# A change to a kernel

A Trainium2 kernel in raw Bass. Each change is traced through the code before it is run; then its result is given, and at the end why.

## The inputs

From the reference program:

~~~python
D_MODEL = 1024
BATCH = 1
SEQ = 512
DEPTH = 1
D_MIX = D_MODEL
D_ATTN = D_MIX // 2
D_CONV = D_MIX - D_ATTN
N_HEADS = 8
HEAD_DIM = D_ATTN // N_HEADS
CONV_WIDTH = 3
MOBA_BLOCK = 256
MOBA_TOPK = 3
Q_CHUNK = 64
ROPE_THETA = 10000.0
EPS = 1e-6
NEG = -1e30
kernel_name = "hymba_moba_shortconv_adaln_block"
_drawn_inputs = setup_inputs
def setup_inputs(seed: int = 0) -> dict:
    key = jax.random.key(seed)
    ks = jax.random.split(key, 13)
    d_in_cols = 4 * D_ATTN + 4 * D_CONV
    x = jax.random.normal(ks[0], (BATCH, SEQ, D_MODEL), jnp.float32)
    c = jax.random.normal(ks[1], (BATCH, D_MODEL), jnp.float32)
    offsets = jax.random.randint(ks[2], (BATCH, 1), 0, 1024, dtype=jnp.int32)
    positions = jnp.arange(SEQ, dtype=jnp.int32)[None, :] + offsets
    w_ada = jax.random.normal(ks[3], (D_MODEL, 3 * D_MODEL), jnp.float32) * (0.5 * D_MODEL ** -0.5)
    b_ada = 0.01 * jax.random.normal(ks[4], (3 * D_MODEL,), jnp.float32)
    g_norm = 1.0 + 0.02 * jax.random.normal(ks[5], (D_MODEL,), jnp.float32)
    w_in = jax.random.normal(ks[6], (D_MODEL, d_in_cols), jnp.float32) * D_MODEL ** -0.5
    w_conv = jax.random.normal(ks[7], (CONV_WIDTH, D_CONV), jnp.float32) * CONV_WIDTH ** -0.5
    g_attn_out = 1.0 + 0.02 * jax.random.normal(ks[8], (D_ATTN,), jnp.float32)
    g_conv_out = 1.0 + 0.02 * jax.random.normal(ks[9], (D_CONV,), jnp.float32)
    w_out = jax.random.normal(ks[10], (D_MIX, D_MODEL), jnp.float32) * D_MIX ** -0.5
    g_final = 1.0 + 0.02 * jax.random.normal(ks[11], (D_MODEL,), jnp.float32)
    return {"x": x, "c": c, "positions": positions, "w_ada": w_ada, "b_ada": b_ada,
            "g_norm": g_norm, "w_in": w_in, "w_conv": w_conv, "g_attn_out": g_attn_out,
            "g_conv_out": g_conv_out, "w_out": w_out, "g_final": g_final}
def setup_inputs(seed=0):
    import zlib
    import numpy as np
    out = dict(_drawn_inputs(seed))
    spreads = {}
    factors = {'b_ada': 6.272, 'g_norm': 7.543, 'g_attn_out': 8.0, 'g_conv_out': 8.0, 'g_final': 2.824}
    for name, (base, spread) in spreads.items():
        noise = np.random.default_rng([zlib.crc32(name.encode()), seed]).standard_normal(out[name].shape)
        drawn = base * np.exp(spread * noise) if base else spread * noise
        out[name] = __import__('jax').numpy.asarray(drawn.astype(out[name].dtype))
    for name, factor in factors.items():
        out[name] = (out[name] * factor).astype(out[name].dtype)
    return out
~~~

## The kernel

This version passes the check below. Parts that the changes do not touch are left out, as marked.

~~~python
import concourse.bass as bass
from concourse import mybir
from contextlib import ExitStack
F32 = mybir.dt.float32
F32R = mybir.dt.float32r
I32 = mybir.dt.int32
ALU = mybir.AluOpType
ACT = mybir.ActivationFunctionType
P = 128
BANK = 512
HD = 64
TAPS = 3
EPS = 1e-6
MASKED = 1e30
PI = 3.141592653589793
TWO_PI_INV = 1.0 / (2.0 * PI)
ROUND = 1.5 * 2.0 ** 23
PI_BELOW = 3.1415925
C_B, C_GN, C_GA, C_GC, C_WC, C_SIGN, C_INVF, N_PRM = 0, 24, 32, 36, 40, 52, 64, 96
UNITS = ["H0", "B0", "Q1", "K1", "ZC0", "ZA0", "C1", "H1", "B1", "ZC1", "Q2", "K2", "ZA1",
         "C2", "H2", "B2", "Q3", "K3", "ZC2", "C3", "H3", "B3", "ZC3", "ZA2", "ZA3"]
U = {name: n for n, name in enumerate(UNITS)}
NU = len(UNITS)
W_CONV0, W_ATTN0, NSLOT = NU, NU + 4, NU + 8
HEAD_W = 896
def two_pi_pieces(bits, low):
    pieces, rest, unit = [], 2.0 * PI, 2.0 ** (3 - bits)
    while unit >= low:
        piece = int(rest / unit) * unit
        if piece:
            pieces.append(piece)
        rest -= piece
        unit /= 2.0 ** bits
    return pieces
def build(nc, x, c, pos, prm_d, ada0_d, ada_d, whead_d, wslots_d, gfin_d, out):
    S, D = x.shape
    KT, TT, NP = D // P, S // P, 4
    assert S == BANK and KT == 8 and TT == 4 and D == 2 * BANK
    NADA = KT + 4
    S_AT = {3: 0, 2: 512, 0: 896, 1: 1024}
    T_AT = {0: 0, 1: 512, 3: 896, 2: 1024}
    S_ORDER = [2, 0, 3, 1]
    TRI = 1280
    SB, TB = [2 * BANK, 5 * BANK], 5 * BANK
    V_BANK = [3, 4, 5, 6]
    PIECES = [(0, 0, 512, 5), (0, 512, 1024, 6), (1, 0, 512, 7), (1, 512, 1024, 4), (2, 0, 512, 1),
              (2, 512, 1024, 0), (3, 0, 512, 2), (3, 512, 768, 3), (3, 768, 1024, 5)]
    gate_d = nc.dram_tensor("gate_row", [P, KT], F32, kind="Internal").ap()
    CONV = PIECES[:7] + [(3, 512, 1024, 3)]
    NC = len(CONV)
    with ExitStack() as ctx:
        cursor = [(nc.sbuf_base + 31) // 32 * 32]
        def at(name, offset, shape, dt=F32):
            return nc.alloc_sbuf_tensor_at(name, [P, *shape], dt, offset=offset)
        def room(size):
            offset = cursor[0]
            cursor[0] = (offset + size + 31) // 32 * 32
            return offset
        def sb(name, shape, dt=F32):
            size = 4
            for n in shape:
                size *= n
            return at(name, room(size), shape, dt)
        def sem(name):
            return ctx.enter_context(nc.semaphore(name))
# ... lines 66 to 71 left out
        w_hi = [at(f"w_hi{i}", base + 8192 * i, [D], F32R) for i in range(6)]
# ... lines 73 to 75 left out
        cos_t, sin_t = sb("cos_t", [S]), sb("sin_t", [S])
# ... lines 77 to 81 left out
        posf = at("posf", base + 4096 + 1024, [TT])
        sin_k, cos_k = at("sin_k", base + 8192, [TT, P]), at("cos_k", base + 10240, [TT, P])
# ... lines 84 to 102 left out
        ada = [at(f"ada{i}", base + 8192 * i, [2, D]) for i in range(4)]
# ... lines 104 to 113 left out
        gate = sb("gate", [D])
        mod_junk = at("mod_junk", base, [D])
        base = cursor[0]
        gfin = sb("gfin", [D])
        c_bc = at("c_bc", base, [D])
        prm = sb("prm", [N_PRM])
        posi = sb("posi", [TT], I32)
        gs, sh, b1 = sb("gs", [KT]), sb("sh", [KT]), sb("b1", [KT])
        acc = sb("acc", [KT])
        gcol = sb("gcol", [KT])
        ssx, ssx_e, rstd = sb("ssx", [TT]), sb("ssx_e", [TT]), sb("rstd", [TT])
        nhalf = sb("nhalf", [8])
        rmin, psums, prec = sb("rmin", [8]), sb("psums", [8]), sb("prec", [8])
        ssy, rsy = sb("ssy", [2, TT]), sb("rsy", [2, TT])
        ss2, fin_e, fin = sb("ss2", [16]), sb("fin_e", [TT]), sb("fin", [TT])
        assert cursor[0] <= nc.sbuf_usable_end, (cursor[0], nc.sbuf_usable_end)
        ps = ctx.enter_context(nc.psum_tensor("ps", [P, 8 * BANK], F32))
        def bank(b, lo=0, hi=BANK, p0=0, p1=P):
            return ps[p0:p1, b * BANK + lo:b * BANK + hi]
        c_in, pos_in, prm_in, gfin_in = sem("c_in"), sem("pos_in"), sem("prm_in"), sem("gfin_in")
        x_in = [sem(f"x_in{m}") for m in range(TT)]
        a0_in = [sem(f"a0_in{i}") for i in range(2)]
        ada_in = [sem(f"ada_in{i}") for i in range(4)]
        raw_in = [sem(f"raw_in{i}") for i in range(3)]
        x2_in, out_done = [sem(f"x2_in{m}") for m in range(TT)], sem("out_done")
        out_left = sem("out_left")
        pool_step, ident_ok, mask_ok, ones_ok, u0_ok = (sem("pool_step"), sem("ident_ok"), sem("mask_ok"),
                                                        sem("ones_ok"), sem("u0_ok"))
        c_silu, cb_out, cb_ok = sem("c_silu"), sem("cb_out"), sem("cb_ok")
        x_sq, x_rstd, x_norm, x_norm3, x_tr = sem("x_sq"), sem("x_rstd"), sem("x_norm"), sem("x_norm3"), sem("x_tr")
        angle, trig_k, trig_tr, trig_ok = sem("angle"), sem("trig_k"), sem("trig_tr"), sem("trig_ok")
        mod_step, mod_ok, b1_ok = sem("mod_step"), sem("mod_ok"), sem("b1_ok")
        h_ok, hhi_ok, hlo_ok = sem("h_ok"), sem("hhi_ok"), sem("hlo_ok")
        hw_hi0, hw_hi, hw_lo, chunk_done, head_out = sem("hw_hi0"), sem("hw_hi"), sem("hw_lo"), sem("chunk_done"), sem("head_out")
# ... lines 148 to 157 left out
        READ_BY = {"C": c_copy, "H": u_ok, "B": y_conv, "ZC": zc_ok, "ZA": za_ok}
# ... lines 159 to 166 left out
        def raw_place(r):
            return raw[r % 3], raw_in[r % 3], 16 * (r // 3 + 1)
        def slot_place(n):
            if n >= W_ATTN0:
                return wa_hi[:, n - W_ATTN0, :], wa_lo[:, n - W_ATTN0, :]
            i = (n + 4) % 6
            return w_hi[i][:, :], w_lo[i][:, :]
        def emptied(n):
            kind, p = UNITS[n][:-1], int(UNITS[n][-1])
            if kind in "QK":
                return rope_m, 2 * p + (2 if kind == "K" else 1)
            return READ_BY[kind], p + 1
        def ada_place(j):
            i = j % 4 if j < KT else j % 2
            before = [jj for jj in range(1, j) if (jj % 4 if jj < KT else jj % 2) == i]
            return ada[i], ada_in[i], 16 * (len(before) + 1)
        def group(g):
            return (yc_raw, yc_hi, yc_lo) if g == 0 else (ya_raw, ya_hi, ya_lo)
# ... lines 185 to 188 left out
        def _(sp):
            def load_raw(r, src, wide):
                dst, arrived, _ = raw_place(r)
                if 3 <= r < KT + 3:
                    sp.wait_ge(hw_lo, r - 2)
                elif r >= KT + 3:
                    sp.wait_ge(s_lo, r - KT - 2)
                sp.dma_start(dst[:, 0:wide], src).then_inc(arrived, 16)
            def load_ada(j):
                dst, arrived, _ = ada_place(j)
                if j >= 4:
                    sp.wait_ge(mod_step, 2 * ((j - 4 if j < 10 else j - 2) + 1))
                sp.dma_start(dst[:, :, :], ada_d[j - 1]).then_inc(arrived, 16)
            for m in range(TT):
                sp.dma_start(xt[:, m, :], x[m * P:(m + 1) * P, :]).then_inc(x_in[m], 16)
            for two in range(2):
                sp.dma_start(ada[0][:, two, :], ada0_d[two]).then_inc(a0_in[two], 16)
            for j in range(KT):
                load_raw(j, whead_d[j], HEAD_W)
                if j + 1 < KT:
                    load_ada(j + 1)
            def heads_together(dst, src, done):
                for of, to in ((0, 0), (32, 64), (64, 32), (96, 96)):
                    sp.dma_start(dst[to:to + 32, :, :].bitcast(F32), src[of:of + 32, :, :].bitcast(F32)).then_inc(done, 16)
            def regroup_q(p):
                sp.wait_ge(q_split, p + 1)
                sp.wait_ge(qk_lo, 2 * p + 1)
                sp.wait_ge(scores, 6 * p)
                heads_together(qd, qt, dup_q)
            def regroup_k(p):
                sp.wait_ge(k_split, p + 1)
                sp.wait_ge(qk_lo, 2 * p + 2)
                sp.wait_ge(scores, 6 * p)
                heads_together(kd, kt, dup_k)
            for n in range(NSLOT):
# ... lines 224 to 233 left out
                if n == NU - 1:
# ... lines 235 to 237 left out
                    sp.dma_start(gfin[:, :], gfin_d.partition_broadcast(P)).then_inc(gfin_in, 16)
            sp.wait_ge(scores, 3 * 2 * NP)
            for m in range(TT):
                sp.dma_start(x2[:, m, :], x[m * P:(m + 1) * P, :]).then_inc(x2_in[m], 16)
            for m in range(TT - 1):
                sp.wait_ge(fin_left, m + 1)
                sp.wait_ge(fin_right, m + 1)
                sp.dma_start(out[m * P:(m + 1) * P, :], x2[:, m, :]).then_inc(out_done, 16)
            m = TT - 1
            for i, lo in enumerate((BANK, BANK + 2 * P)):
                sp.wait_ge(fin_right, TT + i)
                sp.dma_start(out[m * P:(m + 1) * P, lo:lo + 2 * P], x2[:, m, lo:lo + 2 * P]).then_inc(out_done, 16)
            sp.wait_ge(out_done, 16 * (TT + 1))
            sp.wait_ge(out_left, 32)
        @block.scalar
        def _(act):
            nc.scalar.dma_start(crow[0:1, :], c).then_inc(c_in, 16)
            nc.scalar.dma_start(posi[:, :], pos).then_inc(pos_in, 16)
            nc.scalar.dma_start(prm[:, :], prm_d).then_inc(prm_in, 16)
            act.wait_ge(c_in, 16)
            nc.scalar.activation(crow[0:1, :], crow[0:1, :], ACT.Silu).then_inc(c_silu, 1)
            def square_x(m):
                act.wait_ge(x_in[m], 16)
                if m:
                    act.wait_ge(x_sq, m)
                nc.scalar.activation(x_junk[:, :], xt[:, m, :], ACT.Square, scale=D ** -0.5,
                                     accum_out=ssx[:, m:m + 1]).then_inc(x_sq, 1)
            def head_w(j):
                src, arrived, count = raw_place(j)
                act.wait_ge(arrived, count)
                if j >= 4:
                    act.wait_ge(chunk_done, j - 3)
                nc.scalar.activation(w_hi[j % 4][:, 0:HEAD_W], src[:, 0:HEAD_W], ACT.Copy).then_inc(hw_hi, 1)
            def slot(n):
                src, arrived, count = raw_place(KT + n)
                act.wait_ge(arrived, count)
                if 2 <= n < 5:
                    act.wait_ge(chunk_done, n + 3)
                elif n == 5:
                    act.wait_ge(head_out, 7)
                elif n >= W_ATTN0:
                    act.wait_ge(unit_out, NU)
                elif n >= 6:
                    act.wait_ge(unit_out, n - 5)
                nc.scalar.activation(slot_place(n)[0], src[:, :], ACT.Copy).then_inc(s_hi, 1)
            square_x(0)
            square_x(1)
            square_x(2)
            act.wait_ge(angle, angle_steps)
            for src, dst in ((ang, sin_k), (turns, cos_k)):
                nc.scalar.activation(dst[:, :, :].rearrange("p m (r f) -> p m r f", r=4),
                                     src[:, :, :].unsqueeze(2).broadcast_to([P, TT, 4, 32]), ACT.Sin).then_inc(trig_k, 1)
            square_x(3)
            act.wait_ge(trig_tr, 1)
            nc.scalar.activation(sin_t[:, :], bank(2), ACT.Copy, scale=prm[:, C_SIGN:C_SIGN + 1]).then_inc(trig_ok, 1)
            def scale_last_x(lo, hi):
                nc.scalar.activation(xt[:, TT - 1, lo:hi], xt[:, TT - 1, lo:hi], ACT.Copy, scale=rstd[:, TT - 1:TT]
                                     ).then_inc(x_norm3, 1)
            act.wait_ge(x_rstd, TT)
            scale_last_x(0, P)
            for j in range(KT):
# ... lines 299 to 305 left out
                act.wait_ge(x_tr, j + 1)
                if j >= 2:
                    act.wait_ge(hlo_ok, j - 1)
                nc.scalar.activation(h_hi[:, j], bank(0), ACT.Identity, scale=gs[:, j:j + 1],
                                     bias=sh[:, j:j + 1]).then_inc(hhi_ok, 1)
                if j == 0:
                    scale_last_x(P, D)
                    act.wait_ge(trig_tr, 2)
                    nc.scalar.activation(cos_t[:, :], bank(3), ACT.Copy).then_inc(trig_ok, 1)
                nc.scalar.activation(h32[:, j % 2], bank(0), ACT.Identity, scale=gs[:, j:j + 1],
                                     bias=sh[:, j:j + 1]).then_inc(h_ok, 1)
                if j >= KT - 2:
                    slot(j - (KT - 2))
            def q_high(p):
                act.wait_ge(rope_r, 2 * p + 1)
                act.wait_ge(dup_q, 64 * p)
                nc.scalar.activation(qt[:, 0], rq[:, :], ACT.Copy, scale=-(HD ** -0.5)).then_inc(q_split, 1)
            def k_high(p):
                act.wait_ge(rope_r, 2 * p + 2)
                act.wait_ge(dup_k, 64 * p)
                nc.scalar.activation(kt[:, 0], rk[:, :], ACT.Copy).then_inc(k_split, 1)
            def value_high(m):
                act.wait_ge(head_out, 3 + m)
                nc.scalar.activation(v2[:, m, :, 0:HD], bank(V_BANK[m]).rearrange("p (h d) -> p h d", d=HD),
                                     ACT.Copy).then_inc(v_hi, 1)
            def copy_c(p):
                if p == 0:
                    act.wait_ge(head_out, 7)
                else:
                    act.wait_ge(unit_out, U[f"C{p}"] + 1)
                    act.wait_ge(u_ok, p)
                nc.scalar.activation(cz[:, :], bank(7 if p == 0 else U[f"C{p}"] % 2), ACT.Copy).then_inc(c_copy, 1)
            def silu(name):
                n, p = U[name], int(name[2])
                to, ok, used = (zc, zc_ok, yc_gated) if name[1] == "C" else (za, za_ok, ya_gated)
                act.wait_ge(unit_out, n + 1)
                act.wait_ge(used, p)
                nc.scalar.activation(to[:, :], bank(n % 2), ACT.Silu).then_inc(ok, 1)
            def exponents(p, h):
                for n, i in enumerate(S_ORDER):
                    e = 4 * h + n
                    a, w = S_AT[i], P * (i + 1)
                    act.wait_ge(row_min, 8 * p + e + 1)
                    nc.scalar.activation(probs[h][:, a:a + w], probs[h][:, a:a + w], ACT.Exp, scale=-1.0,
                                         bias=rmin[:, e:e + 1], accum_out=psums[:, e:e + 1]).then_inc(exps, 1)
            def probs_high(p, h):
                act.wait_ge(p_tr, 2 * p + h + 1)
                act.wait_ge(pv_out, 2 * p + h)
                nc.scalar.activation(pt_hi[:, :], ps[:, TB:TB + TRI], ACT.Copy).then_inc(p_hi, 1)
            def other_half(p, h):
                act.wait_ge(pv_out, 2 * p + h + 1)
                act.wait_ge(y_attn, 2 * p)
                src = bank(2, p0=64, p1=128) if h == 0 else bank(3, p0=0, p1=64)
                nc.scalar.activation(ytmp[64 * h:64 * h + 64, :], src, ACT.Copy).then_inc(y_tmp, 1)
            def square_y(g, p):
                if g == 0:
                    act.wait_ge(y_conv, p + 1)
                    src = yc[:, :]
                else:
                    act.wait_ge(y_attn, 2 * p + 2)
                    src = ya_raw[:, p]
                if p >= 2:
                    act.wait_ge(sq_add[g], p - 1)
                nc.scalar.activation(sqsum[:, g] if p == 0 else sq[:, g], src, ACT.Square).then_inc(sq_ok[g], 1)
            def y_high(g, p):
                if g == 0:
                    act.wait_ge(yc_gated, p + 1)
                    act.wait_ge(mod_step, 2 * NADA)
                else:
                    act.wait_ge(ya_gated, p + 1)
                    act.wait_ge(pv_out, 2 * NP)
                nc.scalar.activation(group(g)[1][:, p], group(g)[0][:, p], ACT.Copy).then_inc(y_hi, 1)
# ... lines 378 to 471 left out
            def square_out(e):
                m, lo, hi, _ = PIECES[e]
                act.wait_ge(x2_ok, NC + e + 1)
                if e:
                    act.wait_ge(x2_sq, e)
                nc.scalar.activation(sq_junk[:, 0:hi - lo], x2[:, m, lo:hi], ACT.Square, scale=D ** -0.5,
                                     accum_out=ss2[:, e:e + 1]).then_inc(x2_sq, 1)
            def scale_left(m):
                act.wait_ge(fin_rs, m + 1)
                act.wait_ge(x2_g, m + 1)
                nc.scalar.activation(x2[:, m, 0:BANK], x2[:, m, 0:BANK], ACT.Copy,
                                     scale=fin[:, m:m + 1]).then_inc(fin_left, 1)
# ... lines 484 to 497 left out
        def _(pool):
            nc.gpsimd.memset(ident[:, :], 0.0).then_inc(pool_step, 1)
            nc.gpsimd.memset(mask[:, :], 0.0).then_inc(pool_step, 1)
            nc.gpsimd.memset(nhalf[:, :], -0.5).then_inc(pool_step, 1)
            pool.wait_ge(pool_step, 1)
            nc.gpsimd.affine_select(out=ident[:, :], in_=ident[:, :], compare_op=ALU.not_equal, fill=1.0, base=0,
                                    pattern=[[-1, P]], channel_multiplier=1).then_inc(ident_ok, 1)
            pool.wait_ge(pool_step, 3)
            nc.gpsimd.affine_select(out=mask[:, S - P:S], in_=mask[:, S - P:S], compare_op=ALU.is_ge, fill=MASKED,
                                    base=0, pattern=[[-1, P]], channel_multiplier=1).then_inc(mask_ok, 1)
            for m in range(TT):
                pool.wait_ge(x_sq, m + 1)
                nc.gpsimd.tensor_scalar(ssx_e[:, m:m + 1], ssx[:, m:m + 1], EPS, None, ALU.add).then_inc(pool_step, 1)
                pool.wait_ge(pool_step, 4 + m)
                nc.gpsimd.tensor_tensor(rstd[:, m:m + 1], ssx_e[:, m:m + 1], nhalf[:, 0:1], ALU.pow
                                        ).then_inc(x_rstd, 1)
            def slot(n):
                src = raw_place(KT + n)[0]
                hi, lo = slot_place(n)
                pool.wait_ge(s_hi, n + 1)
                nc.gpsimd.tensor_tensor(lo, src[:, :], hi.bitcast(F32), ALU.subtract).then_inc(s_lo, 1)
            def add_square(g, p):
                pool.wait_ge(sq_ok[g], p + 1)
                if p >= 2:
                    pool.wait_ge(sq_add[g], p - 1)
                nc.gpsimd.tensor_tensor(sqsum[:, g], sqsum[:, g], sq[:, g], ALU.add).then_inc(sq_add[g], 1)
            def y_rstd(g):
                pool.wait_ge(ssq_ok, g + 1)
                nc.gpsimd.tensor_tensor(rsy[:, g, :], ssy[:, g, :], nhalf[:, 0:TT], ALU.pow).then_inc(rs_ok, 1)
            def y_low(p):
                pool.wait_ge(y_hi, p + 1)
                nc.gpsimd.tensor_tensor(yc_lo[:, p], yc_raw[:, p], yc_hi[:, p].bitcast(F32), ALU.subtract
                                        ).then_inc(yc_low_ok, 1)
# ... lines 531 to 566 left out
            for m in range(TT):
                if m < TT - 1:
                    pool.wait_ge(x2_sq, 2 * m + 1)
                    if m == 0:
                        pool.wait_ge(gfin_in, 16)
                    nc.gpsimd.tensor_tensor(x2[:, m, 0:BANK], x2[:, m, 0:BANK], gfin[:, 0:BANK], ALU.mult
                                            ).then_inc(x2_g, 1)
                pool.wait_ge(fin_sum, m + 1)
                nc.gpsimd.tensor_tensor(fin[:, m:m + 1], fin_e[:, m:m + 1], nhalf[:, 0:1], ALU.pow
                                        ).then_inc(fin_rs, 1)
        @block.vector
        def _(dve):
            nc.vector.memset(ones[:, :], 1.0).then_inc(ones_ok, 1)
            nc.vector.memset(u[:, 0:TAPS - 1], 0.0).then_inc(u0_ok, 1)
            steps = [0]
            def step(ins):
                ins.then_inc(angle, 1)
                steps[0] += 1
                dve.wait_ge(angle, steps[0])
            dve.wait_ge(pos_in, 16)
            dve.wait_ge(prm_in, 16)
            nc.vector.scalar_tensor_tensor(out=b1[:, :], in0=prm[:, C_B + KT:C_B + 2 * KT], scalar=1.0,
                                           in1=prm[:, C_GN:C_GN + KT], op0=ALU.add, op1=ALU.mult).then_inc(b1_ok, 1)
            nc.vector.tensor_copy(posf[:, :], posi[:, :]).then_inc(b1_ok, 1)
            dve.wait_ge(b1_ok, 2)
            for m in range(TT):
                ins = nc.vector.tensor_scalar(ang[:, m, :], prm[:, C_INVF:C_INVF + 32], posf[:, m:m + 1], None, ALU.mult)
            step(ins)
            step(nc.vector.tensor_scalar(turns[:, :, :], ang[:, :, :], TWO_PI_INV, ROUND, ALU.mult, ALU.add))
            step(nc.vector.tensor_scalar(turns[:, :, :], turns[:, :, :], ROUND, None, ALU.subtract))
# ... lines 597 to 600 left out
            step(nc.vector.scalar_tensor_tensor(out=turns[:, :, :], in0=ang[:, :, :], scalar=-1.0,
                                                in1=ang[:, :, :], op0=ALU.mult, op1=ALU.min))
            nc.vector.tensor_scalar(turns[:, :, :], turns[:, :, :], PI / 2, None, ALU.add).then_inc(angle, 1)
            def mod_half(j, two):
                if j == 0:
                    src = ada[0]
                    dve.wait_ge(a0_in[two], 16)
                else:
                    src, arrived, count = ada_place(j)
                    dve.wait_ge(arrived, count)
                if j == 0:
                    dve.wait_ge(cb_out, 2)
                if j == 1 and two == 0:
                    dve.wait_ge(cb_ok, 2)
                if j or two:
                    dve.wait_ge(mod_step, 2 * j + two)
                c_rows = c_bc[:, :] if j else ps[:, 4 * BANK:6 * BANK]
                if j < KT and two == 0:
                    to, first = acc[:, j:j + 1], 0.0
                elif j < KT:
                    to, first = sh[:, j:j + 1], prm[:, C_B + j:C_B + j + 1]
                else:
                    at = 2 * (j - KT) + two
                    to, first = gcol[:, at:at + 1], prm[:, C_B + 2 * KT + at:C_B + 2 * KT + at + 1]
                dve.tensor_tensor_reduce(mod_junk[:, :], src[:, two, :], c_rows, 1.0, first, ALU.mult, ALU.add,
                                         to).then_inc(mod_step, 1)
            def scale_x(m):
                dve.wait_ge(x_rstd, m + 1)
                nc.vector.tensor_scalar(xt[:, m, :], xt[:, m, :], rstd[:, m:m + 1], None, ALU.mult).then_inc(x_norm, 1)
            scale_x(0)
            scale_x(1)
            scale_x(2)
            mod_half(0, 0)
            mod_half(0, 1)
            src, arrived, count = raw_place(0)
            dve.wait_ge(arrived, count)
            nc.vector.tensor_copy(w_hi[0][:, 0:HEAD_W], src[:, 0:HEAD_W]).then_inc(hw_hi0, 1)
            for i in range(2):
                nc.vector.tensor_copy(c_bc[:, i * BANK:(i + 1) * BANK], bank(4 + i)).then_inc(cb_ok, 1)
            for j in range(KT):
                if j:
                    for two in range(2):
                        mod_half(j, two)
                dve.wait_ge(hw_hi if j else hw_hi0, j if j else 1)
                nc.vector.tensor_tensor(w_lo[j % 4][:, 0:HEAD_W], raw_place(j)[0][:, 0:HEAD_W],
                                        w_hi[j % 4][:, 0:HEAD_W].bitcast(F32), ALU.subtract).then_inc(hw_lo, 1)
                dve.wait_ge(hhi_ok, j + 1)
                dve.wait_ge(h_ok, j + 1)
                nc.vector.tensor_tensor(h_lo[:, j], h32[:, j % 2], h_hi[:, j].bitcast(F32), ALU.subtract
                                        ).then_inc(hlo_ok, 1)
            def rope(name):
                p, k = int(name[1]), name[0] == "K"
                count = 2 * p + k
                if p == 0:
                    b = 1 + k
                    dve.wait_ge(head_out, 1 + k)
                    dve.wait_ge(trig_ok, 2)
                else:
                    b = U[name] % 2
                    dve.wait_ge(unit_out, U[name] + 1)
                if k:
                    dve.wait_ge(rope_r, count)
                    dve.wait_ge(k_split, p)
                else:
# ... lines 665 to 671 left out
            def q_low(p):
                dve.wait_ge(q_split, p + 1)
                dve.wait_ge(rope_r, 2 * p + 1)
                dve.wait_ge(dup_q, 64 * p)
                nc.vector.scalar_tensor_tensor(out=qt[:, 1], in0=rq[:, :], scalar=-(HD ** -0.5),
                                               in1=qt[:, 0].bitcast(F32), op0=ALU.mult, op1=ALU.subtract
                                               ).then_inc(qk_lo, 1)
            def k_low(p):
                dve.wait_ge(k_split, p + 1)
                dve.wait_ge(rope_r, 2 * p + 2)
                dve.wait_ge(dup_k, 64 * p)
                nc.vector.tensor_tensor(kt[:, 1], rk[:, :], kt[:, 0].bitcast(F32), ALU.subtract).then_inc(qk_lo, 1)
            def value_low(m):
                dve.wait_ge(v_hi, m + 1)
                nc.vector.tensor_tensor(v2[:, m, :, HD:P], bank(V_BANK[m]).rearrange("p (h d) -> p h d", d=HD),
                                        v2[:, m, :, 0:HD].bitcast(F32), ALU.subtract).then_inc(v_lo, 1)
# ... lines 688 to 705 left out
            def conv_out(p):
                dve.wait_ge(tap_ok, 3 * p + 3)
                dve.wait_ge(unit_out, U[f"B{p}"] + 1)
                nc.vector.tensor_tensor(yc[:, :], yc[:, :], bank(U[f"B{p}"] % 2), ALU.mult).then_inc(y_conv, 1)
            def conv_gated(p):
                dve.wait_ge(zc_ok, p + 1)
                dve.wait_ge(y_conv, p + 1)
                nc.vector.scalar_tensor_tensor(out=yc_raw[:, p], in0=yc[:, :], scalar=prm[:, C_GC + p:C_GC + p + 1],
                                               in1=zc[:, :], op0=ALU.mult, op1=ALU.mult).then_inc(yc_gated, 1)
            def least(p, h):
                if p == 0 and h == 0:
                    dve.wait_ge(mask_ok, 1)
                if p:
                    dve.wait_ge(p_tr, 2 * (p - 1) + h + 1)
                for n, i in enumerate(S_ORDER):
                    if n != 1:
                        dve.wait_ge(scores, 6 * p + 2 * max(n, 1) + h - 1)
                    a, w = S_AT[i], P * (i + 1)
                    e = 4 * h + n
                    dve.tensor_tensor_reduce(probs[h][:, a:a + w], mask[:, S - w:S], ps[:, SB[h] + a:SB[h] + a + w], 1.0,
                                             3.0e38, ALU.add, ALU.min, rmin[:, e:e + 1]).then_inc(row_min, 1)
            def normalise(p, h):
                dve.wait_ge(exps, 8 * p + 4 * h + 4)
                nc.vector.reciprocal(prec[:, 4 * h:4 * h + 4], psums[:, 4 * h:4 * h + 4]).then_inc(rec_ok, 1)
                dve.wait_ge(rec_ok, 2 * p + h + 1)
                for n, i in enumerate(S_ORDER):
                    a, w = S_AT[i], P * (i + 1)
                    e = 4 * h + n
                    ins = nc.vector.tensor_scalar(probs[h][:, a:a + w], probs[h][:, a:a + w], prec[:, e:e + 1], None,
                                                  ALU.mult)
                ins.then_inc(p_norm, 1)
            def probs_low(p, h):
                dve.wait_ge(p_hi, 2 * p + h + 1)
                nc.vector.tensor_tensor(pt_lo[:, :], ps[:, TB:TB + TRI], pt_hi[:, :].bitcast(F32), ALU.subtract
                                        ).then_inc(p_lo, 1)
            def join_halves(p, h):
                dve.wait_ge(y_tmp, 2 * p + h + 1)
                a, b = 64 * h, 64 * h + 64
                nc.vector.tensor_tensor(ya_raw[a:b, p], ytmp[a:b, :], bank(2 + h, p0=a, p1=b), ALU.add).then_inc(y_attn, 1)
            def attn_gated(p):
                dve.wait_ge(za_ok, p + 1)
                dve.wait_ge(sq_ok[1], p + 1)
                dve.wait_ge(y_attn, 2 * p + 2)
                nc.vector.scalar_tensor_tensor(out=ya_raw[:, p], in0=ya_raw[:, p], scalar=prm[:, C_GA + p:C_GA + p + 1],
                                               in1=za[:, :], op0=ALU.mult, op1=ALU.mult).then_inc(ya_gated, 1)
            def y_sums(g):
                dve.wait_ge(ssq_out, g + 1)
                b = (4, 3)[g]
                nc.vector.tensor_scalar(ssy[:, g, :], bank(b, 0, TT), 1.0 / (NP * P), EPS, ALU.mult, ALU.add
                                        ).then_inc(ssq_ok, 1)
# ... lines 756 to 831 left out
            def y_low(p):
                dve.wait_ge(y_hi, NP + p + 1)
                nc.vector.tensor_tensor(ya_lo[:, p], ya_raw[:, p], ya_hi[:, p].bitcast(F32), ALU.subtract
                                        ).then_inc(ya_low_ok, 1)
# ... lines 836 to 862 left out
            def sum_out(m):
                e = 2 * m
                dve.wait_ge(x2_sq, e + 2)
                nc.vector.tensor_scalar(fin_e[:, m:m + 1], ss2[:, e:e + 1], ss2[:, e + 1:e + 2], EPS,
                                        ALU.add, ALU.add).then_inc(fin_sum, 1)
            def scale_right(m):
                dve.wait_ge(fin_rs, m + 1)
                if m == 0:
                    dve.wait_ge(gfin_in, 16)
                nc.vector.scalar_tensor_tensor(out=x2[:, m, BANK:], in0=x2[:, m, BANK:], scalar=fin[:, m:m + 1],
                                               in1=gfin[:, BANK:], op0=ALU.mult, op1=ALU.mult).then_inc(fin_right, 1)
# ... lines 874 to 896 left out
        def _(pe):
            def mm3(o, a_hi, a_lo, b_hi, b_lo, start, stop):
                nc.tensor.matmul(o, a_hi, b_lo, start=start, stop=False)
                nc.tensor.matmul(o, a_lo, b_hi, start=False, stop=False)
                return nc.tensor.matmul(o, a_hi, b_hi, start=False, stop=stop)
            pe.wait_ge(ones_ok, 1)
            pe.wait_ge(c_silu, 1)
            for i in range(2):
                nc.tensor.matmul(bank(4 + i), ones[0:1, :], crow[0:1, i * BANK:(i + 1) * BANK], start=True, stop=True
                                 ).then_inc(cb_out, 1)
            pe.wait_ge(ident_ok, 1)
            pe.wait_ge(mask_ok, 1)
            def keep_warm(w):
                nc.tensor.matmul(bank(7, 0, w), ident[:, :], mask[:, 0:w], start=True, stop=True)
            keep_warm(BANK)
            for n, (b, src) in enumerate(((2, sin_k), (3, cos_k))):
                pe.wait_ge(trig_k, n + 1)
                for m in range(TT):
                    ins = nc.tensor.transpose(bank(b, m * P, (m + 1) * P), src[:, m, :], ident[:, :])
                ins.then_inc(trig_tr, 1)
            def x_tile(j):
                if j:
                    pe.wait_ge(h_ok, j)
                for m in range(TT):
                    if j == 0:
                        if m < TT - 1:
                            pe.wait_ge(x_norm, m + 1)
                        else:
                            pe.wait_ge(x_norm3, 1)
                    if j == 1 and m == TT - 1:
                        pe.wait_ge(x_norm3, 2)
                    ins = nc.tensor.transpose(bank(0, m * P, (m + 1) * P), xt[:, m, j * P:(j + 1) * P], ident[:, :])
                ins.then_inc(x_tr, 1)
            def head_operands(j):
                i = j % 4
                for b, col in ((1, 0), (2, P)):
                    cols = slice(col, col + P)
                    yield bank(b), w_hi[i][:, cols], w_lo[i][:, cols], h_hi[:, j], h_lo[:, j], True
                for m in range(TT):
                    t = slice(m * P, (m + 1) * P)
                    yield (bank(V_BANK[m]), h_hi[:, j, t], h_lo[:, j, t], w_hi[i][:, 2 * P:2 * P + BANK],
                           w_lo[i][:, 2 * P:2 * P + BANK], False)
                cols = slice(HEAD_W - P, HEAD_W)
                yield bank(7), w_hi[i][:, cols], w_lo[i][:, cols], h_hi[:, j], h_lo[:, j], True
            def head_chunk(j):
                pe.wait_ge(hw_hi if j else hw_hi0, j if j else 1)
                pe.wait_ge(hhi_ok, j + 1)
                operands = list(head_operands(j))
                for n in (0, 5, 6, 3, 4, 1, 2):
                    o, a_hi, _, b_hi, _, _ = operands[n]
                    if j == 0 and n in (3, 4):
                        pe.wait_ge(cb_ok, n - 2)
                    if j == 0 and n in (1, 2):
                        pe.wait_ge(trig_ok, n)
                    nc.tensor.matmul(o, a_hi, b_hi, start=(j == 0), stop=False)
                if j + 1 < KT:
                    x_tile(j + 1)
                pe.wait_ge(hw_lo, j + 1)
                if j == KT - 1:
                    pe.wait_ge(hlo_ok, j + 1)
                    for o, a_hi, a_lo, b_hi, b_lo, _ in head_operands(j):
                        nc.tensor.matmul(o, a_hi, b_lo, start=False, stop=False)
                        ins = nc.tensor.matmul(o, a_lo, b_hi, start=False, stop=True)
                        ins.then_inc(head_out, 1)
                    return
                for o, a_hi, a_lo, b_hi, b_lo, channel_rows in head_operands(j):
                    if channel_rows:
                        nc.tensor.matmul(o, a_lo, b_hi, start=False, stop=False)
                    else:
                        nc.tensor.matmul(o, a_hi, b_lo, start=False, stop=False)
                pe.wait_ge(hlo_ok, j + 1)
                for o, a_hi, a_lo, b_hi, b_lo, channel_rows in head_operands(j):
                    if channel_rows:
                        ins = nc.tensor.matmul(o, a_hi, b_lo, start=False, stop=False)
                    else:
                        ins = nc.tensor.matmul(o, a_lo, b_hi, start=False, stop=False)
                ins.then_inc(chunk_done, 1)
            x_tile(0)
            keep_warm(2 * P)
            for j in range(KT):
                head_chunk(j)
            def unit(name):
                n = U[name]
                hi, lo = slot_place(n)
                pe.wait_ge(s_lo, n + 1)
                if n == 0:
                    pe.wait_ge(h_ok, KT)
                elif n == 1:
                    pe.wait_ge(rope_m, 1)
                else:
                    pe.wait_ge(*emptied(n - 2))
                for k in range(KT):
                    cols = slice(k * P, (k + 1) * P)
                    ins = mm3(bank(n % 2), hi[:, cols], lo[:, cols], h_hi[:, k], h_lo[:, k], k == 0, k == KT - 1)
                ins.then_inc(unit_out, 1)
            def score(p):
                pe.wait_ge(dup_q, 64 * p + 64)
# ... lines 994 to 1011 left out
            def transpose_probs(p, h):
                pe.wait_ge(p_norm, 2 * p + h + 1)
                if h == 0:
                    pe.wait_ge(row_min, 8 * p + 8)
                for i in range(TT):
                    for j in range(i + 1):
                        a = S_AT[i] + j * P
                        o = TB + T_AT[j] + (i - j) * P
                        ins = nc.tensor.transpose(ps[:, o:o + P], probs[h][:, a:a + P], ident[:, :])
                ins.then_inc(p_tr, 1)
            def values(p, h):
                pe.wait_ge(p_hi, 2 * p + h + 1)
                pe.wait_ge(row_min, 8 * p + 8)
                for n, pt in enumerate((pt_hi, pt_lo)):
                    if n:
                        pe.wait_ge(p_lo, 2 * p + h + 1)
                    for j in range(TT):
                        ins = nc.tensor.matmul(bank(2 + h, j * P, BANK), v2[:, j, 2 * p + h, :],
                                               pt[:, T_AT[j]:T_AT[j] + S - j * P],
                                               start=(j == 0 and n == 0), stop=(j == TT - 1 and n == 1))
                ins.then_inc(pv_out, 1)
            def y_squares(g):
                b = (4, 3)[g]
                pe.wait_ge(sq_add[g], NP - 1)
                pe.wait_ge(y_attn, 2 * NP)
                for m in range(TT):
                    t = slice(m * P, (m + 1) * P)
                    ins = nc.tensor.matmul(bank(b, m, m + 1), sqsum[:, g, t], ones[:, 0:1], start=True, stop=True)
                ins.then_inc(ssq_out, 1)
# ... lines 1041 to 1121 left out
_INS = ["x", "c", "positions", "w_ada", "b_ada", "g_norm", "w_in", "w_conv", "g_attn_out", "g_conv_out",
        "w_out", "g_final"]
def host_layout(v):
    import numpy as np
    D, A = 1024, 512
    w_in, w_ada = v["w_in"], v["w_ada"]
    start = {"Q": 0, "K": A, "V": 2 * A, "ZA": 3 * A, "B": 4 * A, "C": 5 * A, "H": 6 * A, "ZC": 7 * A}
    def cols(name):
        kind, p = name[:-1], int(name[-1])
        n = np.arange(P)
        if kind in "QK":
            n = (n // 32 % 2) * 64 + (n // 64) * 32 + n % 32
        return start[kind] + p * P + n
    def columns(a):
        return np.ascontiguousarray(a.reshape(-1, P).T)
    ada = np.empty((12, P, 2, D), np.float32)
    for j in range(12):
        for two in range(2):
# ... lines 1140 to 1143 left out
    whead = np.ascontiguousarray(w_in[:, head].reshape(8, P, HEAD_W))
    slots = [w_in[:, cols(name)].reshape(8, P, P).transpose(1, 0, 2).reshape(P, D) for name in UNITS]
    slots += [v["w_out"][A + p * P:A + (p + 1) * P] for p in range(4)]
    slots += [v["w_out"][p * P:(p + 1) * P] for p in range(4)]
    prm = np.zeros((P, N_PRM), np.float32)
# ... lines 1149 to 1151 left out
    prm[:, C_GA:C_GA + 4] = columns(v["g_attn_out"])
    prm[:, C_GC:C_GC + 4] = columns(v["g_conv_out"])
    prm[:, C_WC:C_WC + 12] = columns(v["w_conv"])
    i = np.arange(P)
    prm[:, C_SIGN] = np.where(i < 64, 1.0, -1.0)
    prm[:, C_INVF:C_INVF + 32] = (10000.0 ** (-np.arange(32) / 32)).astype(np.float32)
    return [("x", v["x"][0]), ("c", v["c"]), ("pos", np.ascontiguousarray(v["positions"].reshape(4, P).T)),
            ("prm", prm), ("ada0", np.ascontiguousarray(ada[0].transpose(1, 0, 2))), ("ada", ada[1:]), ("whead", whead), ("wslots", np.ascontiguousarray(np.stack(slots))),
            ("gfin", v["g_final"])]
def kernel(**inputs):
    import numpy as np
    import concourse.bacc as bacc
    from concourse.bass_utils import run_bass_kernel_spmd as run
    nc = bacc.Bacc("TRN2", target_bir_lowering=False, num_devices=1, dynamic_dma_scratch_size=64)
    arrays, args = {}, []
    given = host_layout({name: np.ascontiguousarray(inputs[name]) for name in _INS})
    for name, a in given:
        a = np.ascontiguousarray(a)
        arrays[f"in_{name}"] = a
        args.append(nc.dram_tensor(f"in_{name}", a.shape, mybir.dt.from_np(a.dtype), kind="ExternalInput").ap())
    args.append(nc.dram_tensor("out_0", inputs["x"].shape[1:], F32, kind="ExternalOutput").ap())
    build(nc, *args)
    r = run(nc, [arrays], core_ids=[0])
    return r.results[0]["out_0"].reshape(inputs["x"].shape)
~~~

## The check

Each version is built for the chip and then run in the instruction-level simulator with its race detector on. The run must end, and the outputs must be finite and agree with the reference within bounds. A version can fail by a data race, a semaphore race, a deadlock, NaN or inf, wrong values, a read of memory that it has not written, or a refusal by the build. The simulator fills memory that was never written with NaN and refuses most reads of bytes that still belong to an earlier tile. The race detector takes semaphore waits and drains, with what follows from them, as order. Queue order serves between TensorE's matmuls and transposes, except in the row-tile case below; on another engine it does not order a compute instruction's write after an earlier compute instruction's read, whatever the distance. It also counts as data races, when nothing orders them, two engines on one PSUM bank and 32-partition quadrant, reads included; two matmuls from different row tiles of one tiling mode into one bank and quadrant; and two Pool instructions in which different Q7 cores both read or both write the same 16 partitions, the cores being counted from each operand's start partition. A wait on an engine's compute instruction covers its earlier compute instructions. Most reads of SBUF or PSUM bytes last written under another tensor's name are refused, padding included.

## Change 1, to the kernel above

~~~diff
--- before.py
+++ after.py
@@ -16,7 +16,7 @@
 TWO_PI_INV = 1.0 / (2.0 * PI)
 ROUND = 1.5 * 2.0 ** 23
 PI_BELOW = 3.1415925
-C_B, C_GN, C_GA, C_GC, C_WC, C_SIGN, C_INVF, N_PRM = 0, 24, 32, 36, 40, 52, 64, 96
+C_B, C_GN, C_GA, C_GC, C_WC, C_SIGN, C_INVF, C_POS, N_PRM = 0, 24, 32, 36, 40, 52, 64, 96, 100
 UNITS = ["H0", "B0", "Q1", "K1", "ZC0", "ZA0", "C1", "H1", "B1", "ZC1", "Q2", "K2", "ZA1",
          "C2", "H2", "B2", "Q3", "K3", "ZC2", "C3", "H3", "B3", "ZC3", "ZA2", "ZA3"]
 U = {name: n for n, name in enumerate(UNITS)}
@@ -32,7 +32,7 @@
         rest -= piece
         unit /= 2.0 ** bits
     return pieces
-def build(nc, x, c, pos, prm_d, ada0_d, ada_d, whead_d, wslots_d, gfin_d, out):
+def build(nc, x, c, prm_d, ada0_d, ada_d, whead_d, wslots_d, gfin_d, out):
     S, D = x.shape
     KT, TT, NP = D // P, S // P, 4
     assert S == BANK and KT == 8 and TT == 4 and D == 2 * BANK
@@ -117,7 +117,6 @@
         gfin = sb("gfin", [D])
         c_bc = at("c_bc", base, [D])
         prm = sb("prm", [N_PRM])
-        posi = sb("posi", [TT], I32)
         gs, sh, b1 = sb("gs", [KT]), sb("sh", [KT]), sb("b1", [KT])
         acc = sb("acc", [KT])
         gcol = sb("gcol", [KT])
@@ -130,7 +129,7 @@
         ps = ctx.enter_context(nc.psum_tensor("ps", [P, 8 * BANK], F32))
         def bank(b, lo=0, hi=BANK, p0=0, p1=P):
             return ps[p0:p1, b * BANK + lo:b * BANK + hi]
-        c_in, pos_in, prm_in, gfin_in = sem("c_in"), sem("pos_in"), sem("prm_in"), sem("gfin_in")
+        c_in, prm_in, gfin_in = sem("c_in"), sem("prm_in"), sem("gfin_in")
         x_in = [sem(f"x_in{m}") for m in range(TT)]
         a0_in = [sem(f"a0_in{i}") for i in range(2)]
         ada_in = [sem(f"ada_in{i}") for i in range(4)]
@@ -199,6 +198,7 @@
                 if j >= 4:
                     sp.wait_ge(mod_step, 2 * ((j - 4 if j < 10 else j - 2) + 1))
                 sp.dma_start(dst[:, :, :], ada_d[j - 1]).then_inc(arrived, 16)
+            sp.dma_start(prm[:, :], prm_d).then_inc(prm_in, 16)
             for m in range(TT):
                 sp.dma_start(xt[:, m, :], x[m * P:(m + 1) * P, :]).then_inc(x_in[m], 16)
             for two in range(2):
@@ -252,8 +252,6 @@
         @block.scalar
         def _(act):
             nc.scalar.dma_start(crow[0:1, :], c).then_inc(c_in, 16)
-            nc.scalar.dma_start(posi[:, :], pos).then_inc(pos_in, 16)
-            nc.scalar.dma_start(prm[:, :], prm_d).then_inc(prm_in, 16)
             act.wait_ge(c_in, 16)
             nc.scalar.activation(crow[0:1, :], crow[0:1, :], ACT.Silu).then_inc(c_silu, 1)
             def square_x(m):
@@ -288,8 +286,9 @@
                 nc.scalar.activation(dst[:, :, :].rearrange("p m (r f) -> p m r f", r=4),
                                      src[:, :, :].unsqueeze(2).broadcast_to([P, TT, 4, 32]), ACT.Sin).then_inc(trig_k, 1)
             square_x(3)
-            act.wait_ge(trig_tr, 1)
-            nc.scalar.activation(sin_t[:, :], bank(2), ACT.Copy, scale=prm[:, C_SIGN:C_SIGN + 1]).then_inc(trig_ok, 1)
+            act.wait_ge(cb_out, 2)
+            for i in range(2):
+                nc.scalar.activation(c_bc[:, i * BANK:(i + 1) * BANK], bank(4 + i), ACT.Copy).then_inc(cb_ok, 1)
             def scale_last_x(lo, hi):
                 nc.scalar.activation(xt[:, TT - 1, lo:hi], xt[:, TT - 1, lo:hi], ACT.Copy, scale=rstd[:, TT - 1:TT]
                                      ).then_inc(x_norm3, 1)
@@ -309,9 +308,10 @@
                 nc.scalar.activation(h_hi[:, j], bank(0), ACT.Identity, scale=gs[:, j:j + 1],
                                      bias=sh[:, j:j + 1]).then_inc(hhi_ok, 1)
                 if j == 0:
+                    act.wait_ge(trig_tr, 1)
+                    nc.scalar.activation(sin_t[:, :], bank(2), ACT.Copy, scale=prm[:, C_SIGN:C_SIGN + 1]).then_inc(trig_ok, 1)
+                    nc.scalar.activation(cos_t[:, :], bank(3), ACT.Copy).then_inc(trig_ok, 1)
                     scale_last_x(P, D)
-                    act.wait_ge(trig_tr, 2)
-                    nc.scalar.activation(cos_t[:, :], bank(3), ACT.Copy).then_inc(trig_ok, 1)
                 nc.scalar.activation(h32[:, j % 2], bank(0), ACT.Identity, scale=gs[:, j:j + 1],
                                      bias=sh[:, j:j + 1]).then_inc(h_ok, 1)
                 if j >= KT - 2:
@@ -511,6 +511,9 @@
                 pool.wait_ge(pool_step, 4 + m)
                 nc.gpsimd.tensor_tensor(rstd[:, m:m + 1], ssx_e[:, m:m + 1], nhalf[:, 0:1], ALU.pow
                                         ).then_inc(x_rstd, 1)
+            src, arrived, count = raw_place(0)
+            pool.wait_ge(arrived, count)
+            nc.gpsimd.tensor_copy(w_hi[0][:, 0:HEAD_W], src[:, 0:HEAD_W]).then_inc(hw_hi0, 1)
             def slot(n):
                 src = raw_place(KT + n)[0]
                 hi, lo = slot_place(n)
@@ -583,11 +586,10 @@
                 ins.then_inc(angle, 1)
                 steps[0] += 1
                 dve.wait_ge(angle, steps[0])
-            dve.wait_ge(pos_in, 16)
             dve.wait_ge(prm_in, 16)
             nc.vector.scalar_tensor_tensor(out=b1[:, :], in0=prm[:, C_B + KT:C_B + 2 * KT], scalar=1.0,
                                            in1=prm[:, C_GN:C_GN + KT], op0=ALU.add, op1=ALU.mult).then_inc(b1_ok, 1)
-            nc.vector.tensor_copy(posf[:, :], posi[:, :]).then_inc(b1_ok, 1)
+            nc.vector.tensor_copy(posf[:, :], prm[:, C_POS:C_POS + TT].bitcast(I32)).then_inc(b1_ok, 1)
             dve.wait_ge(b1_ok, 2)
             for m in range(TT):
                 ins = nc.vector.tensor_scalar(ang[:, m, :], prm[:, C_INVF:C_INVF + 32], posf[:, m:m + 1], None, ALU.mult)
@@ -632,18 +634,16 @@
             scale_x(2)
             mod_half(0, 0)
             mod_half(0, 1)
-            src, arrived, count = raw_place(0)
-            dve.wait_ge(arrived, count)
-            nc.vector.tensor_copy(w_hi[0][:, 0:HEAD_W], src[:, 0:HEAD_W]).then_inc(hw_hi0, 1)
-            for i in range(2):
-                nc.vector.tensor_copy(c_bc[:, i * BANK:(i + 1) * BANK], bank(4 + i)).then_inc(cb_ok, 1)
             for j in range(KT):
-                if j:
+                if j >= 2:
                     for two in range(2):
                         mod_half(j, two)
                 dve.wait_ge(hw_hi if j else hw_hi0, j if j else 1)
                 nc.vector.tensor_tensor(w_lo[j % 4][:, 0:HEAD_W], raw_place(j)[0][:, 0:HEAD_W],
                                         w_hi[j % 4][:, 0:HEAD_W].bitcast(F32), ALU.subtract).then_inc(hw_lo, 1)
+                if j == 0:
+                    for two in range(2):
+                        mod_half(1, two)
                 dve.wait_ge(hhi_ok, j + 1)
                 dve.wait_ge(h_ok, j + 1)
                 nc.vector.tensor_tensor(h_lo[:, j], h32[:, j % 2], h_hi[:, j].bitcast(F32), ALU.subtract
@@ -909,11 +909,11 @@
             def keep_warm(w):
                 nc.tensor.matmul(bank(7, 0, w), ident[:, :], mask[:, 0:w], start=True, stop=True)
             keep_warm(BANK)
-            for n, (b, src) in enumerate(((2, sin_k), (3, cos_k))):
-                pe.wait_ge(trig_k, n + 1)
+            pe.wait_ge(trig_k, 2)
+            for b, src in ((2, sin_k), (3, cos_k)):
                 for m in range(TT):
                     ins = nc.tensor.transpose(bank(b, m * P, (m + 1) * P), src[:, m, :], ident[:, :])
-                ins.then_inc(trig_tr, 1)
+            ins.then_inc(trig_tr, 1)
             def x_tile(j):
                 if j:
                     pe.wait_ge(h_ok, j)
@@ -949,7 +949,7 @@
                     if j == 0 and n in (1, 2):
                         pe.wait_ge(trig_ok, n)
                     nc.tensor.matmul(o, a_hi, b_hi, start=(j == 0), stop=False)
-                if j + 1 < KT:
+                if 0 < j < KT - 1:
                     x_tile(j + 1)
                 pe.wait_ge(hw_lo, j + 1)
                 if j == KT - 1:
@@ -964,6 +964,8 @@
                         nc.tensor.matmul(o, a_lo, b_hi, start=False, stop=False)
                     else:
                         nc.tensor.matmul(o, a_hi, b_lo, start=False, stop=False)
+                if j == 0:
+                    x_tile(1)
                 pe.wait_ge(hlo_ok, j + 1)
                 for o, a_hi, a_lo, b_hi, b_lo, channel_rows in head_operands(j):
                     if channel_rows:
@@ -1155,8 +1157,9 @@
     i = np.arange(P)
     prm[:, C_SIGN] = np.where(i < 64, 1.0, -1.0)
     prm[:, C_INVF:C_INVF + 32] = (10000.0 ** (-np.arange(32) / 32)).astype(np.float32)
-    return [("x", v["x"][0]), ("c", v["c"]), ("pos", np.ascontiguousarray(v["positions"].reshape(4, P).T)),
-            ("prm", prm), ("ada0", np.ascontiguousarray(ada[0].transpose(1, 0, 2))), ("ada", ada[1:]), ("whead", whead), ("wslots", np.ascontiguousarray(np.stack(slots))),
+    prm[:, C_POS:] = np.ascontiguousarray(v["positions"].reshape(4, P).T).view(np.float32)
+    return [("x", v["x"][0]), ("c", v["c"]), ("prm", prm), ("ada0", ada[0].transpose(1, 0, 2)),
+            ("ada", ada[1:]), ("whead", whead), ("wslots", np.ascontiguousarray(np.stack(slots))),
             ("gfin", v["g_final"])]
 def kernel(**inputs):
     import numpy as np
~~~

### Trace

1. The diff, hunk by hunk.
- Constants: `C_POS` = 96 added, `N_PRM` 96 to 100; `prm` widens by 4 columns.
- `build` loses `pos`; `posi` and the semaphore `pos_in` are removed.
- SP: the `prm` DMA is issued first, incrementing `prm_in` by 16.
- ACT: the `posi` and `prm` DMAs leave.
- ACT after `square_x(3)`: the `sin_t` copy leaves; two copies `bank(4 + i)` to `c_bc` arrive, behind `cb_out >= 2`, incrementing `cb_ok`.
- ACT at j == 0: `trig_tr >= 1`, then `sin_t` from bank 2, `cos_t` from bank 3, then `scale_last_x(P, D)`.
- Pool: copy of `raw[0]` into `w_hi[0]` (F32R), incrementing `hw_hi0`.
- DVE: `pos_in` wait removed; `posf` comes from `prm[:, 96:100].bitcast(I32)`.
- DVE: the `w_hi[0]` and `c_bc` copies leave; `mod_half(1, ·)` moves into trip 0 after `w_lo[0]`.
- PE: one `trig_k >= 2` wait, one `trig_tr` increment after eight transposes.
- PE: `x_tile(1)` moves after the first low pass of `head_chunk(0)`.
- Host: positions are stored as raw bits in `prm`.

2. Positions in `prm`. The host writes `positions.reshape(4, P).T` viewed as float32, shape [128, 4], into `prm[:, 96:100]`. The DMA copies float32 to float32, and DVE reads it as I32 under the same tensor name after `dve.wait_ge(prm_in, 16)`. Positions are below 1536, so the bit patterns are subnormal floats, never NaN, and the conversion is exact. Space: `posi` frees 32 bytes, and `prm` grows from 384 to 400, padded to 416, so the total is unchanged.

3. ACT's read of `prm[:, C_SIGN]`. ACT earlier passed `act.wait_ge(angle, angle_steps)`. The `angle` increments come from DVE instructions issued after `dve.wait_ge(prm_in, 16)`, which orders the read after the DMA.

4. Readers of PSUM banks 4 and 5. PE writes them with `nc.tensor.matmul(bank(4 + i), ones[0:1, :], crow[...])`, and `cb_out` reaches 2. DVE reads them in `mod_half(0, two)`: `c_rows = c_bc[:, :] if j else ps[:, 4 * BANK:6 * BANK]`, all 128 partitions of both banks. Its waits for j = 0 are `a0_in[two] >= 16`, `cb_out >= 2`, and for two = 1 `mod_step >= 1`. In the passing code the `c_bc` copies ran on DVE itself, after both halves, so only one engine read those banks. They now run on ACT.

5. Is ACT's read ordered against DVE's? ACT's waits up to the copies: `c_in`, `x_in[0..3]`, `x_sq` up to 3, `angle >= angle_steps`, `cb_out >= 2`.
- The last `angle` increment is on `tensor_scalar(turns, turns, PI / 2, ...)`, which precedes `scale_x(0..2)` and `mod_half(0, 0)` in the DVE stream. It covers nothing later.
- `x_sq` is ACT's own; `cb_out` is PE's and predates both readers.
- No `mod_step` wait stands before the copies; every ACT line from the block's start to the copies is printed. Lines 299 to 305 are left out, but they come after the copies.

So ACT is not ordered after DVE's reads.

6. The other direction: is DVE ordered after ACT's copies? Before `mod_half(0, 0)` DVE waits on `x_rstd >= 3`, from Pool, which waited on `x_sq >= 3`. That is `square_x(2)`, issued before the copies. The `cb_ok >= 2` wait sits under `if j == 1 and two == 0`, after both j = 0 halves. Left-out lines 597 to 600 precede the last `angle` increment, which ACT needs before its copies, so they cannot hold a wait on `cb_ok`. Neither direction has an edge. The Trainium skill, "PSUM — Partial Sum Buffer", states that two engines on one bank and quadrant collide, a ScalarE read against a VectorE read included. The check counts the same. ACT's read of bank 4, then bank 5, against DVE's `tensor_tensor_reduce` over banks 4 and 5 is a data race on every schedule.

7. A further consequence. `head_chunk(0)` writes `V_BANK[2]` = 5 and `V_BANK[3]` = 6 for n = 5, 6 behind `cb_ok >= n - 2` for n in (3, 4).
Correction: operand 2 + m is `V_BANK[m]`, so n = 3 is bank 4 behind `cb_ok >= 1` and n = 4 is bank 5 behind `cb_ok >= 2`. `cb_ok` no longer covers DVE's reads. The remaining cover is `hhi_ok >= 1`, whose activation needs `sh[:, 0]` from `mod_half(0, 1)`; that wait lies in the left-out lines 299 to 305 and is not judged here.

8. Pool's copy into `w_hi[0]`. It waits on `raw_in[0] >= 16` and touches SBUF only, with source and destination both starting at partition 0. Its neighbour, the `rstd` power, shares no bytes with it. PE and DVE still wait on `hw_hi0 >= 1`. `w_hi[0]` lies at a `base` defined in left-out lines, so any overlap with earlier tensors cannot be formed. The Trainium skill does not say whether a GpSimd `tensor_copy` may write float32r; a refusal there cannot be shown from the printed lines.

9. Trig path. PE: `trig_k >= 2`, eight transposes into banks 2 and 3, `trig_tr` = 1 on the last; matmuls complete in program order per the Trainium skill, "TensorE: Matmul & The Clock Gate". ACT reads bank 2 (`trig_ok` = 1), then bank 3 (`trig_ok` = 2). PE writes bank 2 at n = 1 behind `trig_ok >= 1` and bank 3 at n = 2 behind `trig_ok >= 2`. Both pairs match.

10. Cycle check for trip 0.
- PE: `x_tile(0)` gives `x_tr` = 1; seven high matmuls; `hw_lo >= 1`; first low pass; `x_tile(1)` needs `h_ok >= 1`, `x_norm3 >= 2`; then `hlo_ok >= 1`.
- ACT gives `hhi_ok` = 1, `trig_ok` = 2, `x_norm3` = 2 and `h_ok` = 1 with only `x_tr >= 1` and `trig_tr >= 1` from PE among the printed waits.
- DVE: `hw_lo` = 1 needs only Pool. `mod_half(1, 0)` needs `ada_in[1] >= 16`, `cb_ok >= 2`, `mod_step >= 2`, all reachable. Then `hlo_ok` = 1.
- Trip 3 runs `mod_half(3, ·)` at `mod_step` 6 and 7 and `x_tile(4)`; trip 7 has no `x_tile`. `x_tile(1..7)` are each issued once.

No cycle appears in the printed waits.

11. Weighing. The unordered reads of banks 4 and 5 by ACT and DVE are certain on every schedule and occur in the opening phase, so they rank first. The Pool float32r write and unseen overlaps are only possible. The forecast is a data race: a PSUM bank conflict between the `c_bc` copies and `mod_half(0, ·)`.

Verdict before the run: it fails with a data race (chance of passing: 3 in 100).

### Result

The version failed with a data race.

~~~text
PsumBankConflict: PSUM bank conflict (core 0): DVE READ(ps) and the earlier Activation READ(ps) both use PSUM bank 4, partitions 0-31, and nothing orders them: the earlier instruction is Activation instruction #9 and engine DVE is only synchronized with Activation instructions through #5.
Prior Instruction I-348 : ACT Activation wait:S[cb_out]>=2 out=[dt.float32@c_bc_119_set:[[1024, 128], [1, 512]]] in=[dt.float32@ps_set+2048:[[4096, 128], [1, 512]], 0, 1, 0] func=ActivationFunctionType.Copy  update:S[cb_ok]++1
Current Instruction I-981 : DVE TENSOR_TENSOR_REDUCE wait:S[cb_out]>=2 out=[dt.float32@mod_junk_117_set:[[1024, 128], [1, 1024]], dt.float32@acc_124_set:[[8, 128], [1, 1]]] in=[dt.float32@ada0_103_set:[[2048, 128], [1, 1024]], dt.float32@ps_set+2048:[[4096, 128], [1, 1024]], 0, 1] isa_opcode=174 verify=True op_name=TENSOR_TENSOR_REDUCE rd1_en=True subdim=0 shape=CustomDveShape.TTSS imm2=0.0 row=1 perf_max=0 stateful=False 
~~~

## Trying a fix

Steps 4 to 6 found this fault. The earlier instruction #9, Activation I-348, copies bank 4 to `c_bc`; DVE I-981 is `mod_half(0, 0)`, synchronized only through Activation #5. ACT must wait for both `mod_step` increments, which cover banks 4 and 5 and step 7's PE writes.

~~~diff
--- before.py
+++ after.py
@@ -288,4 +288,5 @@
             square_x(3)
             act.wait_ge(cb_out, 2)
+            act.wait_ge(mod_step, 2)
             for i in range(2):
                 nc.scalar.activation(c_bc[:, i * BANK:(i + 1) * BANK], bank(4 + i), ACT.Copy).then_inc(cb_ok, 1)
~~~

Both DVE reads now finish before ACT's copies, and `cb_ok` carries that order to PE. No cycle appears: `mod_half(0, 1)` needs `a0_in`, `cb_out`, earlier DVE work and `x_rstd >= 3`, all before this wait. The third `mod_step` increment follows the first two through DVE's own wait. Remaining risk is a hidden overlap, such as Pool's `w_hi[0]` copy or ACT's later `trig_tr` wait against left-out lines; it looks small. Chance of passing: 85 in 100.

The patched version passed the check.

The patched version passed, so the wait and the changes around it hold under the check; it was not run on a chip. The patch cures the fault. It gives up any overlap of the `mod_half(0, two)` reads with ACT's copies and what follows them in ACT's stream, `scale_last_x(0, P)` first. "ACT must wait" above is too strict. A DVE wait for `cb_ok >= 2` before `mod_half(0, 0)` would order the pair the other way, but PE's writes to banks 4 and 5 would then rest on `hhi_ok >= 1` and the left-out lines 299 to 305; no run tested it.

## Why change 1 failed

The check counts two engines on one PSUM bank and quadrant, with nothing to order them, as a data race, read against read included. Before the change the copies ran on DVE after both halves, so one engine alone read banks 4 and 5 there.

The hazard is real on the chip when the two reads overlap in time: the page named in step 6 reports status 1004, and that colliding readers mostly get wrong data.

The trace in hindsight. Steps 4 to 6 decided it, and they hold. Step 7's first sentence, "`V_BANK[3]` = 6 for n = 5, 6 behind `cb_ok >= n - 2`", was false and was corrected there: n = 3 is bank 4, n = 4 is bank 5. Its remark that `cb_ok` no longer covers DVE's reads is true of the failing version; whether `hhi_ok >= 1` covers them rests on left-out lines. In the patched version the question falls away, since `cb_ok` follows `mod_step >= 2`. Step 8's float32r doubt is settled for the build and the check, which accepted Pool's copy. Steps 8 and 10 rested partly on left-out lines; the passing run showed neither an overlap nor a cycle there.

To carry over. When a PSUM access moves to another engine, list every access by other engines to the same bank and quadrant, reads and writes alike, and find an order for each pair, by waits or drains, direct or through other engines. A shared wait on the producing matmul orders neither reader against the other, and unordered reads of one bank and quadrant by two engines can collide on the chip and are a data race under the check.
